# A change to a kernel

A Trainium2 kernel in raw Bass for eight cores. Each change is traced through the code before it is run; then its result is given, and at the end why.

## The inputs

From the reference program:

~~~python
D_MODEL = 1024
BATCH = 8
SEQ = 2048
DEPTH = 2
DEC_BATCH = 128
DEC_SEQ = 1
PAST_LEN = 8192
N_A_LAYERS = DEPTH // 2
N_B_LAYERS = DEPTH - N_A_LAYERS
CHUNK = 128
A_WIDTH = 2 * D_MODEL
A_GROUPS = 8
A_GROUP_DIM = A_WIDTH // A_GROUPS
HEAD_DIM = 64
N_HEADS = D_MODEL // HEAD_DIM
N_KV_HEADS = 4
GQA_GROUP = N_HEADS // N_KV_HEADS
WINDOW = 128
Q_BLOCK = 128
ROT_DIM = HEAD_DIM // 4
ROPE_THETA = 500000.0
EPS = 1e-5
BUF_LEN = min(WINDOW, PAST_LEN)
def setup_inputs(seed: int = 0) -> dict:
    key = jax.random.key(seed)
    ks = jax.random.split(key, 20)
    f32 = jnp.float32
    nrm = lambda k, shape, scale: jax.random.normal(k, shape, f32) * scale
    return {
        'x_prompt': nrm(ks[0], (BATCH, SEQ, D_MODEL), 1.0),
        'x_sample': nrm(ks[1], (DEC_BATCH, DEC_SEQ, D_MODEL), 1.0),
        'cache_k': nrm(ks[2], (DEC_BATCH, BUF_LEN, N_KV_HEADS, HEAD_DIM), 1.0),
        'cache_v': nrm(ks[3], (DEC_BATCH, BUF_LEN, N_KV_HEADS, HEAD_DIM), 1.0),
        'norm_a': 1.0 + nrm(ks[4], (N_A_LAYERS, D_MODEL), 0.1),
        'w_in_a': nrm(ks[5], (N_A_LAYERS, D_MODEL, 3 * A_WIDTH), D_MODEL ** -0.5),
        'v_norm_a': 1.0 + nrm(ks[6], (N_A_LAYERS, A_WIDTH), 0.1),
        'w_s_a': nrm(ks[7], (N_A_LAYERS, A_GROUPS, CHUNK, CHUNK), CHUNK ** -0.5),
        'b_s_a': 1.0 + nrm(ks[8], (N_A_LAYERS, A_GROUPS, CHUNK), 0.1),
        'w_out_a': nrm(ks[9], (N_A_LAYERS, A_WIDTH, D_MODEL), A_WIDTH ** -0.5),
        'kv_norm': 1.0 + nrm(ks[10], (D_MODEL,), 0.1),
        'w_kv': nrm(ks[11], (D_MODEL, 2 * N_KV_HEADS * HEAD_DIM), D_MODEL ** -0.5),
        'norm_b': 1.0 + nrm(ks[12], (N_B_LAYERS, D_MODEL), 0.1),
        'w_in_b': nrm(ks[13], (N_B_LAYERS, D_MODEL, 2 * N_HEADS * HEAD_DIM), D_MODEL ** -0.5),
        'sinks_b': nrm(ks[14], (N_B_LAYERS, N_HEADS), 1.0),
        'w_out_b': nrm(ks[15], (N_B_LAYERS, N_HEADS * HEAD_DIM, D_MODEL), (N_HEADS * HEAD_DIM) ** -0.5),
        'final_norm': 1.0 + nrm(ks[16], (D_MODEL,), 0.1),
    }
~~~

## The kernel

This version passes the check below. Parts that the changes do not touch are left out, as marked.

~~~python
import contextlib
import numpy as np
import concourse.bass as bass
import concourse.mybir as mybir
from concourse.bass_utils import run_bass_kernel_spmd
F32 = mybir.dt.float32
BF16 = mybir.dt.bfloat16
AF = mybir.ActivationFunctionType
ALU = mybir.AluOpType
AX = mybir.AxisListType
NCORES = 8
D = 1024
SEQ = 2048
NT = SEQ // 128
NS = 16
AW = 2048
EPS = 1e-5
NEG = -1.0e30
LN2 = 0.6931471805599453
class Region:
    def __init__(self, lo, hi):
        self.lo = lo
        self.hi = hi
    def take(self, n):
        at = self.lo
        self.lo += -(-n // 32) * 32
        assert self.lo <= self.hi, (self.lo, self.hi)
        return at
    def split(self, n):
        at = self.take(n)
        return Region(at, at + n)
class Count:
    def __init__(self, sem):
        self.sem = sem
        self.n = 0
    def up(self, ins):
        ins.then_inc(self.sem, 1)
        self.n += 1
        return self.n
def n_x(blk, c):
    return c + 1 if blk == 0 else 5 + (blk - 1) * 4 + c + 1
def n_v(blk, cb, c):
    return cb * 5 + c + 1 if blk == 0 else 20 + (blk - 1) * 16 + cb * 4 + c + 1
n_h = n_x
def n_cc(blk, cc):
    return blk * 16 + cc + 1
def n_z(blk, cc):
    return cc + 1 if blk == 0 else 17 + (blk - 1) * 16 + cc + 1
def n_o(blk, c, db):
    return 2 * c + db + 1 if blk == 0 else 10 + (blk - 1) * 8 + 2 * c + db + 1
def n_b(t):
    return 1 if t == 0 else 2 if t == NT else t + 2
def n_th(t, j):
    return 2 * (n_b(t) - 1) + j + 1
def y_n(t):
    return t + 1
SAMPLE_AT = {1: "tS", 2: "kS0", 3: "kS1", 4: "kS2", 5: "kS3", 6: "sS", 7: "pT", 8: "pm", 9: "oS", 10: "out0", 11: "out1"}
def build_program():
    nc = bass.Bass("TRN2", target_bir_lowering=False)
    V, S, G, P, SP = nc.vector, nc.scalar, nc.gpsimd, nc.tensor, nc.sync
    def din(name, shape):
        return nc.dram_tensor(name, list(shape), F32, kind="ExternalInput").ap()
    def dout(name, shape):
        return nc.dram_tensor(name, list(shape), F32, kind="ExternalOutput").ap()
# ... lines 65 to 95 left out
    nav = dout("nav", [NS, AW])
    h1s = nc.dram_tensor("h1s", [SEQ + 128, D], F32).ap()
    hTs = nc.dram_tensor("hTs", [NT, 128, D], BF16).ap()
    es = contextlib.ExitStack()
    with es:
        base = -(-nc.sbuf_base // 64) * 64
        top = nc.sbuf_top - 64
        es.enter_context(nc.sbuf_tensor("arena", [128, (nc.sbuf_top - base) // 128 * 32], F32))
        def sem(name):
            return es.enter_context(nc.semaphore(name))
        def sb(name, shape, dt, rg):
            n = 4 if dt == F32 else 2
            for s in shape[1:]:
                n *= s
            return nc.alloc_sbuf_tensor_at("sb_" + name, list(shape), dt, offset=rg.take(n))
        rg = Region(base, top)
        rc = rg.split(1408)
        WA = [None] * 12
# ... lines 114 to 117 left out
        bk = [es.enter_context(nc.psum_tensor(f"ps_bk{i}", [128, 512], F32)) for i in range(8)]
        bkT = [b[:].bitcast(BF16).rearrange("p (k t) -> p k t", k=8) for b in bk]
        identb = sb("identb", [128, 128], BF16, rc)
# ... lines 121 to 128 left out
        ssvs = sb("ssvs", [128, 4], F32, rc)
        sv4 = sb("sv4", [128, 4], F32, rc)
        rsv4 = sb("rsv4", [128, 4], F32, rc)
        ssv1 = sb("ssv1", [128, 1], F32, rc)
        tmv = sb("tmv", [128, 1], F32, rc)
        rsv = sb("rsv", [128, 1], F32, rc)
# ... lines 135 to 137 left out
        mhalf = sb("mhalf", [128, 4], F32, rc)
        hTsm = sb("hTsm", [128, 8, NS], BF16, rc)
        ra = Region(rg.lo, top)
        WO = [sb(f"WO{i}", [128, 16, 512], BF16, ra) for i in range(2)]
        wsTm = sb("wsTm", [128, 8, 128], BF16, ra)
        cmask = sb("cmask", [128, 128], BF16, ra)
        btile = sb("btile", [128, 8, 128], BF16, ra)
        bs0 = sb("bs0", [128, 8], F32, ra)
        w00 = sb("w00", [128, 8], F32, ra)
# ... lines 147 to 153 left out
        wsss = sb("wsss", [128, 8, NS], BF16, ra)
# ... lines 155 to 165 left out
        gvrow = wo1f[:, 0:AW]
        vf32 = wo1f[:, AW:2 * AW]
        WB = [WA[4], WA[5], WA[6], WA[7], WA[0]]
        WOB = [WA[8], WA[1]]
# ... lines 170 to 234 left out
        sSb = pD[:, 0:258].rearrange("p (a k) -> p a k", a=2)
        d_ident, d_ga, d_xss, d_gvrow, d_nav = (sem(n) for n in ("d_ident", "d_ga", "d_xss", "d_gvrow", "d_nav"))
        d_small = sem("d_small")
        d_xs = [sem(f"d_xs{i}") for i in range(2)]
        d_x0 = [sem(f"d_x0{i}") for i in range(4)]
        d_wa = [sem(f"d_wa{i}") for i in range(12)]
        d_wo = [sem(f"d_wo{i}") for i in range(2)]
        d_mix = sem("d_mix")
        d_hs = [sem(f"d_hs{i}") for i in range(2)]
        d_h1 = [sem(f"d_h1_{i}") for i in range(2)]
        d_h1s = sem("d_h1s")
        d_hTst = sem("d_hTst")
        d_hTb = [sem(f"d_hTb{i}") for i in range(3)]
# ... lines 248 to 254 left out
        pe_x, pe_v, pe_g, pe_u, pe_gs, pe_z, pe_o = (sem("pe_" + n) for n in ("x", "v", "g", "u", "gs", "z", "o"))
        act_sq, act_xn = sem("act_sq"), sem("act_xn")
        act_vsq, act_silu, act_vf = sem("act_vsq"), sem("act_silu"), sem("act_vf")
        pool_xm, pool_xr, pool_rv = sem("pool_xm"), sem("pool_xr"), sem("pool_rv")
        dve_xT, dve_v, dve_sv, dve_svm, dve_wss, dve_cm = (
            sem("dve_" + n) for n in ("xT", "v", "sv", "svm", "wss", "cm"))
        dve_y1, dve_zz, dve_h, dve_smp, dve_yTs, dve_nav = (sem("dve_" + n) for n in ("y1", "zz", "h", "smp", "yTs", "nav"))
# ... lines 262 to 276 left out
        w_in_v = w_in_a.rearrange("(k p) c -> p k c", p=128)
        w_out_v = w_out_a.rearrange("(k p) c -> p k c", p=128)
# ... lines 279 to 281 left out
        def sp_program():
            SP.dma_start(out=x0[0][:], in_=xp[0:128, :]).then_inc(d_x0[0], 16)
            SP.dma_start(out=gaT[:], in_=gaT_d[:, :]).then_inc(d_ga, 16)
            SP.dma_start(out=x0[1][:], in_=xp[128:256, :]).then_inc(d_x0[1], 16)
            SP.dma_start(out=x0[2], in_=xp[256:384, :]).then_inc(d_x0[2], 16)
            SP.dma_start(out=x0[3], in_=xp[384:512, :]).then_inc(d_x0[3], 16)
            SP.dma_start(out=hsA[0][0:NS, :], in_=xsm[:, :]).then_inc(d_xss, 16)
            SP.dma_start(out=gvrow[0:NS, :], in_=gv_row.partition_broadcast(NS)).then_inc(d_gvrow, 16)
            SP.dma_start(out=gvT[:], in_=gvT_d[:, :]).then_inc(d_small, 16)
            SP.dma_start(out=bs0[:], in_=bs0_d.partition_broadcast(128)).then_inc(d_small, 16)
            SP.dma_start(out=w00[:], in_=w00_d.partition_broadcast(128)).then_inc(d_small, 16)
            SP.dma_start(out=gkvT[:], in_=gkvT_d[:, :]).then_inc(d_small, 16)
            SP.dma_start(out=gbT[:], in_=gbT_d[:, :]).then_inc(d_small, 16)
            def store_hT(blk, c):
                SP.wait_ge(dve_hT, n_h(blk, c))
                SP.dma_start(out=hTs[blk * 4 + c], in_=wss[c][:].rearrange("p k t -> p (k t)")).then_inc(d_hTst, 16)
            for blk in range(4):
                if blk > 0:
                    store_hT(blk - 1, 2)
                    store_hT(blk - 1, 3)
                if blk == 0:
                    SP.wait_ge(dve_nav, 1)
                    SP.dma_start(out=nav[:, :], in_=vf32[0:NS, :]).then_inc(d_nav, 16)
                if blk < 3:
                    for c in range(2):
                        r0 = ((blk + 1) * 4 + c) * 128
                        SP.wait_ge(act_xn, n_x(blk, 2 + c))
                        SP.dma_start(out=xs[c][:], in_=xp[r0:r0 + 128, :]).then_inc(d_xs[c], 16)
                for c in range(2):
                    r0 = (blk * 4 + c) * 128
                    if blk == 0:
                        SP.wait_ge(pe_z, n_z(0, 16))
                        SP.wait_ge(act_xn, n_x(0, 4))
                    else:
                        SP.wait_ge(d_h1[c], nth(2 * blk))
# ... lines 317 to 339 left out
            def load_hT(t):
                if t >= 3:
                    SP.wait_ge(pe_b[4], n_b(t - 3))
                SP.dma_start(out=hTb[t % 3][:].rearrange("p k t -> p (k t)"), in_=hTs[t]).then_inc(d_hTb[t % 3], 16)
                if t >= 3:
                    SP.wait_ge(pool_rot, n_b(t - 3))
                SP.dma_start(out=rope[t % 3][:], in_=rope_d[t * 128:(t + 1) * 128, :]).then_inc(d_rope[t % 3], 16)
            def load_h1(t):
                if t >= 4:
                    SP.wait_ge(act_yn, y_n(t - 4))
                SP.dma_start(out=hsB[t % 4][:], in_=h1s[t * 128:(t + 1) * 128, :]).then_inc(d_hsB[t % 4], 16)
            def store_y(t):
                SP.wait_ge(pool_out, y_n(t))
                SP.dma_start(out=yp[t * 128:(t + 1) * 128, :], in_=yn[t % 2][:]).then_inc(d_y[t % 2], 16)
# ... lines 354 to 370 left out
            for t in range(NT + 2):
# ... lines 372 to 391 left out
                if t == 14:
                    SP.wait_ge(pool_yS, 1)
                    SP.dma_start(out=ysm[:, :], in_=hsS[0:NS, :]).then_inc(d_ys, 16)
            SP.wait_ge(d_nav, 16)
            SP.wait_ge(d_nkp, 32)
            SP.wait_ge(d_cpy, nth(2 * NS))
# ... lines 398 to 401 left out
        def pe_program():
            def x_T(blk, c):
                n = NS if c == 4 else 128
                P.wait_ge(act_xn, n_x(blk, c))
                if n_x(blk, c) == 1:
                    P.wait_ge(d_ident, 16)
                else:
                    P.wait_ge(dve_xT, n_x(blk, c) - 1)
                src = xsn[c % 2]
                for k in range(8):
                    ins = P.transpose(bkT[6][:, k, 0:n], src[0:n, k * 128:(k + 1) * 128], identb[0:n, 0:n])
                ins.then_inc(pe_x, 1)
            def v_part(blk, cb, c):
# ... lines 415 to 417 left out
                if blk == 0 and c == 0:
                    P.wait_ge(d_wa[4 + cb], 16)
                if blk > 0 and cb == 0:
                    P.wait_ge(dve_h, n_o(blk - 1, 2 + c // 2, c % 2))
                    if blk == 1 and c < 2:
                        P.wait_ge(dve_h, n_o(0, 4, c))
                if i > 4:
                    P.wait_ge(dve_v, i - 4)
                n = NS if c == 4 else 128
                pt = bk[(i - 1) % 4]
                for k in range(8):
                    lhs = xTs[:, k, :] if c == 4 else xT[:, k, c * 128:(c + 1) * 128]
                    ins = P.matmul(pt[0:n, :], lhs, WA[4 + cb][:, k, :], start=(k == 0), stop=(k == 7))
                ins.then_inc(pe_v, 1)
            def gate_up(blk, cc):
                co = (cc % 4) * 128
                wu, wg = WA[cc // 4], WA[8 + cc // 4]
                pg, pu = bk[cc % 2], bk[2 + cc % 2]
                if blk == 0 and cc % 4 == 0:
                    P.wait_ge(d_wa[8 + cc // 4], 16)
                if cc < 2:
                    P.wait_ge(dve_v, n_v(blk, 3, 4 if blk == 0 else 3))
                else:
                    P.wait_ge(act_silu, n_cc(blk, cc - 2) + (1 if blk else 0))
                for k in range(8):
                    ins = P.matmul(pg[:], wg[:, k, co:co + 128], xT[:, k, :], start=(k == 0), stop=(k == 7))
                ins.then_inc(pe_g, 1)
                if blk == 0 and cc % 4 == 0:
                    P.wait_ge(d_wa[cc // 4], 16)
                if cc >= 2:
                    P.wait_ge(dve_y1, n_cc(blk, cc - 2))
                for k in range(8):
                    ins = P.matmul(pu[:], wu[:, k, co:co + 128], xT[:, k, :], start=(k == 0), stop=(k == 7))
                ins.then_inc(pe_u, 1)
                if blk == 0:
                    for o, w in ((0, wg), (16 * NS, wu)):
# ... lines 454 to 457 left out
            def mix(blk, cc):
                pz = bk[4 + cc % 2]
                if cc == 0:
                    P.wait_ge(dve_wss, blk + 1)
                if cc >= 2:
                    P.wait_ge(dve_zz, n_cc(blk, cc - 2))
                for c in range(4):
                    ins = P.matmul(pz[:, c * 128:(c + 1) * 128], vraw[c][:, cc * 128:(cc + 1) * 128], wss[c][:, cc // 2, :],
                                   start=True, stop=True)
                ins.then_inc(pe_z, 1)
            def out_part(blk, c, db):
                i = n_o(blk, c, db)
                n = NS if c == 4 else 128
                pt = bk[(2 * c + db) % 4]
                if c < 2:
                    if 2 * c + db < 2:
                        P.wait_ge(act_silu, n_cc(blk, 15) + (1 if blk else 0))
                    else:
                        P.wait_ge(dve_y1, n_cc(blk, 15))
                else:
                    P.wait_ge(dve_h, i - 4)
                if blk == 0 and c == 0:
                    P.wait_ge(d_wo[db], 16)
                if c == 4 and db == 0:
                    P.wait_ge(dve_yTs, 1)
                for cc in range(16):
                    if c == 0 and db == 0:
                        P.wait_ge(pool_y, n_cc(blk, cc))
                    lhs = yTs[:, cc, :] if c == 4 else yT[:, cc, c * 128:(c + 1) * 128]
                    ins = P.matmul(pt[0:n, :], lhs, WO[db][:, cc, :], start=(cc == 0), stop=(cc == 15))
                ins.then_inc(pe_o, 1)
            def h_T(blk, c):
                i = n_h(blk, c)
                n = NS if c == 4 else 128
                P.wait_ge(act_hn, i)
                if i == 1:
                    P.wait_ge(act_silu, 17)
                    P.wait_ge(dve_smp, 3)
                else:
                    P.wait_ge(dve_hT, i - 1)
                for k in range(8):
                    ins = P.transpose(bkT[7][:, k, 0:n], hn[c % 2][0:n, k * 128:(k + 1) * 128], identb[0:n, 0:n])
                ins.then_inc(pe_h, 1)
            for blk in range(4):
# ... lines 502 to 521 left out
                if blk == 0:
                    P.wait_ge(dve_smp, 2)
                    P.wait_ge(dve_zz, n_cc(0, 14))
                    for cc in range(16):
                        ins = P.matmul(bk[4][:, cc * NS:(cc + 1) * NS], vraws[0:NS, cc * 128:(cc + 1) * 128],
                                       wsss[0:NS, cc // 2, :], start=True, stop=True)
                    ins.then_inc(pe_z, 1)
                for c in range(4):
                    out_part(blk, c, 0)
                    if blk < 3 and c != 1:
                        x_T(blk + 1, c)
                    out_part(blk, c, 1)
                    if blk < 3 and c == 0:
                        x_T(blk + 1, 1)
# ... lines 536 to 591 left out
            def k_T(t):
                P.wait_ge(pool_rot, n_b(t))
                P.wait_ge(act_kx, n_b(t))
                P.wait_ge(act_b2, n_b(t))
                if t == 0:
                    P.wait_ge(dve_hT, n_h(3, 3))
                for p in range(2):
                    ins = P.transpose(bkT[7][:, p, :], qk[t % 2][:, 16 + 2 * p:18 + 2 * p, :].rearrange("p h d -> p (h d)"), identb[:])
                ins.then_inc(pe_kT, 1)
            def q_T(t):
                P.wait_ge(pool_rot, n_b(t))
                P.wait_ge(act_b2, n_b(t))
                P.wait_ge(act_b1, n_b(t))
                P.wait_ge(dve_sg, n_th(NT if t == 0 else t, 0))
                for m in range(8):
                    ins = P.transpose(bkT[4][:, m, :], qk[t % 2][:, 2 * m:2 * m + 2, :].rearrange("p h d -> p (h d)"), identb[:])
                ins.then_inc(pe_qT, 1)
# ... lines 609 to 624 left out
            def p_T(s):
                P.wait_ge(act_e, s + 1)
                if s == 0:
                    P.wait_ge(dve_h, n_o(3, 3, 1))
                elif (s - 1) % 4 == 3:
                    P.wait_ge(act_PT, s // 4)
                else:
                    P.wait_ge(dve_PT, (s - 1) // 4 * 3 + (s - 1) % 4 + 1)
                for h in range(4):
                    for b in range(2):
                        ins = P.transpose(bkT[2][:, 2 * h + b, :], Pb[s % 2][:, h, b * 128:(b + 1) * 128], identb[:])
                ins.then_inc(pe_PT, 1)
# ... lines 637 to 652 left out
            def og_T(t):
                P.wait_ge(pool_og, 2 * t + 2)
                if t + 2 < NT:
                    P.wait_ge(act_b1, n_b(t + 2))
                if t > 0:
                    P.wait_ge(dve_add, 2 * (t - 1) + 1)
                for m in range(8):
                    ins = P.transpose(bkT[6][:, m, :], og[t % 2][:, m * 128:(m + 1) * 128], identb[:])
                ins.then_inc(pe_ogT, 1)
            def out(t, db):
                P.wait_ge(act_ogT, t + 1)
                if t == 0:
                    P.wait_ge(d_wa[8 if db == 0 else 1], 32)
                if db == 1:
                    if t + 2 < NT:
                        P.wait_ge(dve_qT, t + 3)
                    else:
                        P.wait_ge(dve_add, 2 * (t - 1) + 2)
                for m in range(8):
                    ins = P.matmul([pC, pA][db][:], ogT[t % 2][:, m, :], WOB[db][:, m, :], start=(m == 0), stop=(m == 7))
                ins.then_inc(pe_out, 1)
# ... lines 674 to 790 left out
            def x_norm(blk, c):
                n = NS if c == 4 else 128
                src = hsA[0] if c == 4 else x0[c] if blk == 0 else xs[c % 2]
                S.wait_ge(pool_xr, n_x(blk, c))
                S.activation(out=xsn[c % 2][0:n, :], in_=src[0:n, :], func=AF.Copy, scale=rsx[0:n, c % 2:c % 2 + 1]).then_inc(act_xn, 1)
# ... lines 796 to 811 left out
            def h_norm(blk, c):
                i = n_h(blk, c)
                n = NS if c == 4 else 128
                S.wait_ge(dve_h, n_o(blk, c, 1))
                if i > 2:
                    S.wait_ge(pe_h, i - 2)
                S.activation(out=hn[c % 2][0:n, :], in_=hsA[c % 2][0:n, :], func=AF.Square, accum_out=ssh[0:n, :]).then_inc(act_hsq, 1)
                S.wait_ge(pool_rs, i)
                S.activation(out=hn[c % 2][0:n, :], in_=hsA[c % 2][0:n, :], func=AF.Copy, scale=rsh[0:n, 0:1]).then_inc(act_hn, 1)
# ... lines 821 to 886 left out
            def tanh(t, j):
                n = NS if t == NT else 128
                S.wait_ge(pe_b[3 + j], n_b(t))
                if n_b(t) > 1:
                    S.wait_ge(dve_sg, n_th(t, j) - 2)
                S.activation(out=th[j][0:n, :], in_=pj[3 + j][0:n, :], func=AF.Tanh, scale=0.5).then_inc(act_th, 1)
            def exps(t, g):
                s = 4 * t + g
                S.wait_ge(dve_nm, s + 1)
                if s >= 2:
                    S.wait_ge(pe_PT, s - 1)
                for h in range(4):
                    ins = S.activation(out=Pb[s % 2][:, h, :], in_=Sm[s % 2][:, h, :], func=AF.Exp, scale=-1.0,
                                       bias=nm[t % 2][:, 4 * g + h:4 * g + h + 1])
                ins.then_inc(act_e, 1)
            def sink_e(t, half):
                hs = slice(8 * half, 8 * half + 8)
                S.wait_ge(pool_sm, 2 * t + half + 1)
                if t >= 2:
                    S.wait_ge(dve_den, 2 * (t - 2) + half + 1)
                S.activation(out=esk[t % 2][:, hs], in_=sm[t % 2][:, hs], func=AF.Exp).then_inc(act_es, 1)
            def y_sq(t):
                S.wait_ge(dve_add, 2 * t + 2)
                if t >= 2:
                    S.wait_ge(d_y[t % 2], nth(t // 2))
                S.activation(out=yn[t % 2][:], in_=hsB[t % 4][:], func=AF.Square, accum_out=ssy[:]).then_inc(act_ysq, 1)
            def y_norm(t):
                S.wait_ge(pool_yr, t + 1)
                S.activation(out=yn[t % 2][:], in_=hsB[t % 4][:], func=AF.Copy, scale=rsy[:, 0:1]).then_inc(act_yn, 1)
            def og_T(t):
                S.wait_ge(pe_ogT, t + 1)
                if t >= 2:
                    S.wait_ge(pe_out, 2 * (t - 2) + 2)
                S.activation(out=ogT[t % 2][:], in_=bkT[6], func=AF.Copy).then_inc(act_ogT, 1)
# ... lines 921 to 975 left out
        def dve_program():
            def x_T(blk, c):
                n = NS if c == 4 else 128
                dst = xTs[:] if c == 4 else xT[:, :, c * 128:(c + 1) * 128]
                V.wait_ge(pe_x, n_x(blk, c))
                if blk == 0 and c == 0:
                    V.wait_ge(d_ga, 16)
                V.tensor_tensor(out=dst, in0=bkT[6][:, :, 0:n], in1=gaT[:].unsqueeze(2).broadcast_to([128, 8, n]),
                                op=ALU.mult).then_inc(dve_xT, 1)
            def v_cast(blk, cb, c):
                i = n_v(blk, cb, c)
                cs = slice(cb * 512, (cb + 1) * 512)
                V.wait_ge(act_vsq, i)
                if c == 4:
                    V.tensor_copy(out=vraws[0:NS, cs], in_=bk[(i - 1) % 4][0:NS, :]).then_inc(dve_v, 1)
                else:
                    V.tensor_copy(out=vraw[c][:, cs], in_=bk[(i - 1) % 4][:]).then_inc(dve_v, 1)
            def zz(blk, cc):
                V.wait_ge(pe_z, n_z(blk, cc))
                if n_cc(blk, cc) > 2:
                    V.wait_ge(pool_y, n_cc(blk, cc) - 2)
                V.scalar_tensor_tensor(
                    out=zzb[cc % 2][:].rearrange("p (c i) -> p c i", c=4),
                    in0=bk[4 + cc % 2][:].rearrange("p (c i) -> p c i", c=4), scalar=gvT[:, cc:cc + 1],
                    in1=btile[:, cc // 2, :].unsqueeze(1).broadcast_to([128, 4, 128]),
                    op0=ALU.mult, op1=ALU.add).then_inc(dve_zz, 1)
            def h_add(blk, c, db):
                n = NS if c == 4 else 128
                hc = slice(db * 512, (db + 1) * 512)
                V.wait_ge(pe_o, n_o(blk, c, db))
                if db == 0:
                    if c == 4:
                        V.wait_ge(d_xss, 32)
                    else:
                        V.wait_ge(d_hs[c % 2], nth(2 * blk + c // 2 + 1))
                hb = hsA[0] if c == 4 else hsA[c % 2]
                V.tensor_tensor(out=hb[0:n, hc], in0=bk[(2 * c + db) % 4][0:n, :], in1=hb[0:n, hc],
                                op=ALU.add).then_inc(dve_h, 1)
            def h_T(blk, c):
                n = NS if c == 4 else 128
                V.wait_ge(pe_h, n_h(blk, c))
                dst = hTsm[:] if c == 4 else wss[c][:]
                V.tensor_copy(out=dst, in_=bkT[7][:, :, 0:n]).then_inc(dve_hT, 1)
            def fold(j):
                V.wait_ge(d_wa[(4, 5, 6, 7, 0)[j]], 32)
                if j == 0:
                    V.wait_ge(d_small, 80)
                for k in range(8):
                    gb, gk = gbT[:, k:k + 1], gkvT[:, k:k + 1]
                    w = WB[j]
                    if j == 0:
                        wq = w[:, k, 0:320].rearrange("p (x c) -> p x c", x=2)[:, :, 0:128]
                        V.tensor_scalar(out=wq, in0=wq, scalar1=gb, scalar2=None, op0=ALU.mult)
                        V.tensor_scalar(out=w[:, k, 128:160], in0=w[:, k, 128:160], scalar1=gk, scalar2=None, op0=ALU.mult)
                        ins = V.tensor_scalar(out=w[:, k, 288:512], in0=w[:, k, 288:512], scalar1=gk, scalar2=None, op0=ALU.mult)
                    elif j <= 2:
                        V.tensor_scalar(out=w[:, k, 0:384], in0=w[:, k, 0:384], scalar1=gb, scalar2=None, op0=ALU.mult)
                        ins = V.tensor_scalar(out=w[:, k, 384:512], in0=w[:, k, 384:512], scalar1=gk, scalar2=None, op0=ALU.mult)
                    else:
                        ins = V.tensor_scalar(out=w[:, k, :], in0=w[:, k, :], scalar1=gb, scalar2=None, op0=ALU.mult)
                ins.then_inc(dve_wg, 1)
            for blk in range(4):
                if blk == 0:
                    for c in range(5):
                        x_T(0, c)
                    for c in range(5):
                        v_cast(0, 0, c)
                    V.wait_ge(d_mix, 48)
                    V.tensor_tensor(out=wsTm[:], in0=wsTm[:], in1=cmask[:].unsqueeze(1).broadcast_to([128, 8, 128]),
                                    op=ALU.mult).then_inc(dve_cm, 1)
                    for cb in range(1, 4):
                        for c in range(5):
                            v_cast(0, cb, c)
                else:
                    for cb in range(4):
                        for c in range(4):
                            v_cast(blk, cb, c)
                            if cb == 0 and c == 3:
                                h_T(blk - 1, 4 if blk == 1 else 3)
                V.wait_ge(act_vsq, n_v(blk, 3, 4 if blk == 0 else 3))
                n = blk + 1 + (1 if blk else 0)
                V.reduce_sum(out=sv4[:], in_=ssv[:].rearrange("p (c b) -> p c b", c=4), axis=AX.X).then_inc(dve_sv, 1)
                V.wait_ge(dve_sv, n)
                V.tensor_scalar(out=sv4[:], in0=sv4[:], scalar1=1.0 / AW, scalar2=EPS, op0=ALU.mult,
                                op1=ALU.add).then_inc(dve_svm, 1)
                V.wait_ge(pool_rv, n)
                if blk == 0:
                    V.wait_ge(dve_cm, 1)
                if blk > 0:
                    V.wait_ge(d_hTst, nth(4 * blk))
                for c in range(4):
                    ins = V.tensor_scalar(out=wss[c][:], in0=wsTm[:], scalar1=rsv4[:, c:c + 1], scalar2=None, op0=ALU.mult)
                ins.then_inc(dve_wss, 1)
                if blk == 0:
                    V.reduce_sum(out=ssv1[0:NS, :], in_=ssvs[0:NS, :], axis=AX.X).then_inc(dve_sv, 1)
                    V.wait_ge(dve_sv, 2)
                    V.tensor_scalar(out=tmv[0:NS, :], in0=ssv1[0:NS, :], scalar1=1.0 / AW, scalar2=EPS, op0=ALU.mult,
                                    op1=ALU.add).then_inc(dve_svm, 1)
                    V.wait_ge(pool_rv, 2)
                    V.wait_ge(d_small, 80)
                    V.wait_ge(d_gvrow, 16)
                    V.tensor_tensor(out=wsss[0:NS], in0=identb[0:NS, 0:NS].unsqueeze(1).broadcast_to([NS, 8, NS]),
                                    in1=w00[0:NS].unsqueeze(2).broadcast_to([NS, 8, NS]), op=ALU.mult).then_inc(dve_smp, 1)
                    V.wait_ge(dve_smp, 1)
                    V.tensor_scalar(out=wsss[0:NS], in0=wsss[0:NS], scalar1=rsv[0:NS, 0:1], scalar2=None,
                                    op0=ALU.mult).then_inc(dve_smp, 1)
                    V.wait_ge(act_vf, 4)
                    V.scalar_tensor_tensor(out=vf32[0:NS, :], in0=vf32[0:NS, :], scalar=rsv[0:NS, 0:1], in1=gvrow[0:NS, :],
                                           op0=ALU.mult, op1=ALU.mult).then_inc(dve_nav, 1)
                for cc in range(16):
                    V.wait_ge(pe_u, n_cc(blk, cc))
                    V.wait_ge(act_silu, n_cc(blk, cc) + (1 if blk else 0))
                    V.tensor_tensor(out=yT[:, cc, :], in0=bk[2 + cc % 2][:], in1=sgb[cc % 2][:], op=ALU.mult).then_inc(dve_y1, 1)
                    if cc > 0:
                        zz(blk, cc - 1)
                    if blk == 3 and cc in (8, 12):
                        fold(cc // 4 - 2)
                zz(blk, 15)
                if blk == 0:
                    w = 16 * NS
                    v3 = lambda ap: ap.rearrange("p (c t) -> p c t", c=16)
                    V.wait_ge(act_silu, 17)
                    V.tensor_tensor(out=sgb[0][:, 0:w], in0=bk[7][:, w:2 * w], in1=sgb[0][:, 0:w], op=ALU.mult).then_inc(dve_smp, 1)
                    V.wait_ge(pe_z, n_z(0, 16))
                    V.wait_ge(pool_y, 15)
                    V.tensor_tensor(out=v3(zzb[0][:, 0:w]), in0=v3(bk[4][:, 0:w]),
                                    in1=gvT[:].unsqueeze(2).broadcast_to([128, 16, NS]), op=ALU.mult).then_inc(dve_smp, 1)
                    V.wait_ge(dve_smp, 4)
                    V.tensor_tensor(out=zzb[0][:, 0:w].rearrange("p (g r) -> p g r", g=8),
                                    in0=zzb[0][:, 0:w].rearrange("p (g r) -> p g r", g=8),
                                    in1=bs0[:].unsqueeze(2).broadcast_to([128, 8, 2 * NS]), op=ALU.add).then_inc(dve_smp, 1)
                    V.wait_ge(dve_smp, 5)
                    V.tensor_tensor(out=yTs[:].rearrange("p c t -> p (c t)"), in0=zzb[0][:, 0:w], in1=sgb[0][:, 0:w],
                                    op=ALU.mult).then_inc(dve_yTs, 1)
                for c in range(4):
                    h_add(blk, c, 0)
                    if blk < 3 and c != 1:
                        x_T(blk + 1, c)
                    h_add(blk, c, 1)
                    if blk < 3 and c == 0:
                        x_T(blk + 1, 1)
# ... lines 1117 to 1124 left out
            def gate(t, j):
                n = NS if t == NT else 128
                dst = sgS if t == NT else sg[t % 2]
                cs = slice(512 * j, 512 * j + 512)
                V.wait_ge(act_th, n_th(t, j))
                if 2 <= t < NT:
                    V.wait_ge(pool_sgr, 2 * (t - 2) + j + 1)
                V.scalar_tensor_tensor(out=dst[0:n, cs], in0=th[j][0:n, :], scalar=1.0, in1=pj[3 + j][0:n, :], op0=ALU.add,
                                       op1=ALU.mult).then_inc(dve_sg, 1)
            def k_T(t):
                V.wait_ge(pe_kT, t + 1)
                if t == 0:
                    V.wait_ge(pool_set, 1)
                if t >= 2:
                    V.wait_ge(pe_S, 4 * (t - 2) + 4)
                V.tensor_copy(out=kTr[:, :, t % 3, :], in_=bkT[7][:, 0:2, :]).then_inc(dve_kT, 1)
            def q_T(t):
                V.wait_ge(pe_qT, t + 1)
                if t >= 2:
                    V.wait_ge(pe_S, 4 * (t - 2) + 4)
                V.tensor_copy(out=qT[t % 2][:], in_=bkT[4]).then_inc(dve_qT, 1)
# ... lines 1146 to 1158 left out
            def p_T(s):
                V.wait_ge(pe_PT, s + 1)
                if s >= 2:
                    V.wait_ge(pe_PV, s - 1)
                V.tensor_copy(out=PTb[s % 2][:], in_=bkT[2]).then_inc(dve_PT, 1)
# ... lines 1164 to 1178 left out
            def add(t, db):
                hc = slice(db * 512, (db + 1) * 512)
                V.wait_ge(pe_out, 2 * t + db + 1)
                if db == 0:
                    V.wait_ge(d_hsB[t % 4], nth(t // 4 + 1))
                V.tensor_tensor(out=hsB[t % 4][:, hc], in0=[pC, pA][db][:], in1=hsB[t % 4][:, hc], op=ALU.add).then_inc(dve_add, 1)
# ... lines 1185 to 1246 left out
            V.tensor_scalar(out=sinkl[:], in0=sink[:], scalar1=LN2, scalar2=None, op0=ALU.add)
            V.tensor_scalar(out=sinkcn[:], in0=sinkc[:], scalar1=-1.0, scalar2=None, op0=ALU.mult).then_inc(dve_set, 1)
            for t in (0, NT):
                gate(t, 0)
# ... lines 1251 to 1279 left out
        def pool_program():
            def load_wa(i):
                G.dma_start(out=WA[i][:], in_=w_in_v[:, :, i * 512:(i + 1) * 512]).then_inc(d_wa[i], 16)
            def x_rs(blk, c):
                i = n_x(blk, c)
                n = NS if c == 4 else 128
                G.wait_ge(act_sq, i)
                col = slice(c % 2, c % 2 + 1)
                G.tensor_scalar(out=tmx[0:n, col], in0=ssx[0:n, col], scalar1=1.0 / D, scalar2=EPS, op0=ALU.mult,
                                op1=ALU.add).then_inc(pool_xm, 1)
                G.wait_ge(pool_xm, i)
                G.tensor_tensor(out=rsx[0:n, col], in0=tmx[0:n, col], in1=mhalf[0:n, 0:1], op=ALU.pow).then_inc(pool_xr, 1)
            def v_rs(blk):
                G.wait_ge(dve_svm, blk + 1 + (1 if blk else 0))
                G.tensor_tensor(out=rsv4[:], in0=sv4[:], in1=mhalf[:], op=ALU.pow).then_inc(pool_rv, 1)
            G.memset(mhalf[:], -0.5).then_inc(pool_c, 1)
            G.dma_start(out=identb[:], in_=ident_d[:, :]).then_inc(d_ident, 16)
            load_wa(4)
            load_wa(5)
            G.wait_ge(pool_c, 1)
            x_rs(0, 0)
            load_wa(6)
            x_rs(0, 1)
            load_wa(7)
            x_rs(0, 2)
            G.dma_start(out=cmask[:], in_=cmask_d[:, :]).then_inc(d_mix, 16)
            G.dma_start(out=wsTm[:].rearrange("p g i -> p (g i)"), in_=wsT_d[:, :]).then_inc(d_mix, 16)
            x_rs(0, 3)
            G.dma_start(out=btile[:].rearrange("p g i -> p (g i)"), in_=bs_d.partition_broadcast(128)).then_inc(d_mix, 16)
            load_wa(0)
            x_rs(0, 4)
            for i in (8, 1, 9, 2, 10, 3, 11):
                load_wa(i)
            G.dma_start(out=WO[0][:], in_=w_out_v[:, :, 0:512]).then_inc(d_wo[0], 16)
            v_rs(0)
            G.wait_ge(dve_svm, 2)
            G.tensor_tensor(out=rsv[0:NS, :], in0=tmv[0:NS, :], in1=mhalf[0:NS, 0:1], op=ALU.pow).then_inc(pool_rv, 1)
            G.wait_ge(d_nav, 16)
            G.dma_start(out=WO[1][:], in_=w_out_v[:, :, 512:1024]).then_inc(d_wo[1], 16)
            def h_rs(blk, c):
                i = n_h(blk, c)
                n = NS if c == 4 else 128
                G.wait_ge(act_hsq, i)
                G.tensor_scalar(out=msh[0:n, :], in0=ssh[0:n, :], scalar1=1.0 / D, scalar2=EPS, op0=ALU.mult,
                                op1=ALU.add).then_inc(pool_ms, 1)
                G.wait_ge(pool_ms, i)
                G.tensor_tensor(out=rsh[0:n, :], in0=msh[0:n, :], in1=mhalf[0:n, 0:1], op=ALU.pow).then_inc(pool_rs, 1)
            def mul_y(blk, cc):
                G.wait_ge(dve_zz, n_cc(blk, cc))
                G.tensor_tensor(out=yT[:, cc, :], in0=zzb[cc % 2][:], in1=yT[:, cc, :], op=ALU.mult).then_inc(pool_y, 1)
            for blk in range(4):
                if blk > 0:
                    v_rs(blk)
                if blk == 3:
                    G.wait_ge(pe_v, n_v(3, 3, 3))
                    for j in range(4):
                        G.dma_start(out=WB[j][:], in_=w_b_v[:, :, j * 512:(j + 1) * 512]).then_inc(d_wa[4 + j], 16)
                for cc in range(16):
                    if cc > 0:
                        mul_y(blk, cc - 1)
                    if blk < 3 and cc in (5, 9):
                        x_rs(blk + 1, cc // 4 - 1)
                    if blk == 3 and cc == 4:
                        G.wait_ge(pe_u, n_cc(3, 3))
                        G.dma_start(out=WB[4][:], in_=w_b_v[:, :, 2048:2560]).then_inc(d_wa[0], 16)
                        G.wait_ge(pe_g, n_cc(3, 3))
                        G.dma_start(out=WOB[0][:], in_=w_outb_v[:, :, 0:512]).then_inc(d_wa[8], 16)
                    if blk == 3 and cc == 8:
                        G.wait_ge(pe_u, n_cc(3, 7))
                        G.dma_start(out=WOB[1][:], in_=w_outb_v[:, :, 512:1024]).then_inc(d_wa[1], 16)
                mul_y(blk, 15)
                for c in range(4):
                    t = blk * 4 + c
                    if blk < 3 and c < 2:
                        x_rs(blk + 1, c + 2)
                    G.wait_ge(dve_h, n_o(blk, c, 1))
                    G.dma_start(out=h1s[t * 128:(t + 1) * 128, :], in_=hsA[c % 2][:]).then_inc(d_h1[c % 2], 16)
                    h_rs(blk, c)
                if blk == 0:
                    G.wait_ge(dve_h, n_o(0, 4, 1))
                    G.dma_start(out=h1s[SEQ:SEQ + NS, :], in_=hsA[0][0:NS, :]).then_inc(d_h1s, 16)
                    h_rs(0, 4)
            G.wait_ge(pe_o, n_o(3, 3, 1))
            G.memset(kTr[:, :, 2, :], 0.0)
            G.memset(va[2][:, :, 0:64], 0.0)
# ... lines 1365 to 1367 left out
            def rotary(t):
# ... lines 1369 to 1379 left out
                G.tensor_tensor(out=rA[0:n].rearrange("p x h d -> p (x h) d"), in0=x[0:n].rearrange("p (h d) -> p h d", d=8),
                                in1=rp[0:n, 0:8].unsqueeze(1).broadcast_to([n, 40, 8]), op=ALU.mult).then_inc(pool_ra, 1)
                for w in range(2):
                    G.tensor_tensor(out=rB[0:n, w], in0=x[0:n, 160 * w:160 * w + 160].rearrange("p (h d) -> p h d", d=8),
# ... lines 1384 to 1392 left out
            def sink_m(t, half):
                hs = slice(8 * half, 8 * half + 8)
                G.wait_ge(dve_nm, 4 * t + 2 * half + 2)
                if t >= 2:
                    G.wait_ge(act_es, 2 * (t - 2) + half + 1)
                G.tensor_tensor(out=sm[t % 2][:, hs], in0=nm[t % 2][:, hs], in1=sinkl[:, hs], op=ALU.add).then_inc(pool_sm, 1)
# ... lines 1399 to 1416 left out
            def y_rs(t):
                G.wait_ge(act_ysq, t + 1)
                G.tensor_scalar(out=msy[:], in0=ssy[:], scalar1=1.0 / D, scalar2=EPS, op0=ALU.mult, op1=ALU.add).then_inc(pool_ym, 1)
                G.wait_ge(pool_ym, t + 1)
                G.tensor_tensor(out=rsy[:], in0=msy[:], in1=mhalf[:, 0:1], op=ALU.pow).then_inc(pool_yr, 1)
            def y_out(t):
                G.wait_ge(act_yn, t + 1)
                if t == 0:
                    G.wait_ge(d_gf, 16)
                G.tensor_tensor(out=yn[t % 2][:], in0=yn[t % 2][:], in1=gfrow[:], op=ALU.mult).then_inc(pool_out, 1)
# ... lines 1427 to 1481 left out
    cmask = (j <= i).astype(np.float32)
# ... lines 1483 to 1489 left out
def _head_order():
    return np.array([4 * (2 * (c // 4) + half) + c % 4 for c in range(8) for half in range(2)])
_NC_CACHE = {}
def kernel(x_prompt, x_sample, cache_k, cache_v, norm_a, w_in_a, v_norm_a, w_s_a, b_s_a, w_out_a,
# ... lines 1494 to 1505 left out
    shared = dict(
# ... lines 1507 to 1511 left out
        w00=f(np.asarray(w_s_a)[0, :, 0, 0]), bs=f(np.asarray(b_s_a)[0].reshape(-1)),
        bs0=f(np.asarray(b_s_a)[0, :, 0]), sinks=f(np.asarray(sinks_b).reshape(-1)[ho]),
        sinkc=f(np.tile(np.asarray(sinks_b).reshape(-1)[ho].reshape(2, 8).T, (NS, 1))),
# ... lines 1515 to 1531 left out
    R = res.results
# ... lines 1533 to 1538 left out
    nav = np.concatenate([R[c]["nav"] for c in range(NCORES)]).reshape(1, 128, 1, AW).astype(np.float32)
    return (y_prompt, y_sample, nk_p, nv_p, nk_s, nv_s, nav)
~~~

## The check

Each version is built for the chip and then run in the instruction-level simulator with its race detector on. The run must end, and the outputs must be finite and agree with the reference within bounds. A version can fail by a data race, a semaphore race, a deadlock, NaN or inf, wrong values, a read of memory that it has not written, or a refusal by the build. The simulator fills memory that was never written with NaN and refuses most reads of bytes that still belong to an earlier tile.

## Change 1, to the kernel above

~~~diff
--- before.py
+++ after.py
@@ -47,6 +47,8 @@
 def n_z(blk, cc):
     return cc + 1 if blk == 0 else 17 + (blk - 1) * 16 + cc + 1
 def n_o(blk, c, db):
+    if blk == 0 and c < 2:
+        return 2 * db + c + 1
     return 2 * c + db + 1 if blk == 0 else 10 + (blk - 1) * 8 + 2 * c + db + 1
 def n_b(t):
     return 1 if t == 0 else 2 if t == NT else t + 2
@@ -238,6 +240,7 @@
         d_xs = [sem(f"d_xs{i}") for i in range(2)]
         d_x0 = [sem(f"d_x0{i}") for i in range(4)]
         d_wa = [sem(f"d_wa{i}") for i in range(12)]
+        d_wa8b, d_wa0b = sem("d_wa8b"), sem("d_wa0b")
         d_wo = [sem(f"d_wo{i}") for i in range(2)]
         d_mix = sem("d_mix")
         d_hs = [sem(f"d_hs{i}") for i in range(2)]
@@ -286,6 +289,7 @@
             SP.dma_start(out=x0[2], in_=xp[256:384, :]).then_inc(d_x0[2], 16)
             SP.dma_start(out=x0[3], in_=xp[384:512, :]).then_inc(d_x0[3], 16)
             SP.dma_start(out=hsA[0][0:NS, :], in_=xsm[:, :]).then_inc(d_xss, 16)
+            SP.wait_ge(d_wa[4], 16)
             SP.dma_start(out=gvrow[0:NS, :], in_=gv_row.partition_broadcast(NS)).then_inc(d_gvrow, 16)
             SP.dma_start(out=gvT[:], in_=gvT_d[:, :]).then_inc(d_small, 16)
             SP.dma_start(out=bs0[:], in_=bs0_d.partition_broadcast(128)).then_inc(d_small, 16)
@@ -300,13 +304,15 @@
                     store_hT(blk - 1, 2)
                     store_hT(blk - 1, 3)
                 if blk == 0:
-                    SP.wait_ge(dve_nav, 1)
-                    SP.dma_start(out=nav[:, :], in_=vf32[0:NS, :]).then_inc(d_nav, 16)
+                    SP.wait_ge(pe_v, n_v(0, 3, 4))
                 if blk < 3:
                     for c in range(2):
                         r0 = ((blk + 1) * 4 + c) * 128
                         SP.wait_ge(act_xn, n_x(blk, 2 + c))
                         SP.dma_start(out=xs[c][:], in_=xp[r0:r0 + 128, :]).then_inc(d_xs[c], 16)
+                if blk == 0:
+                    SP.wait_ge(dve_nav, 1)
+                    SP.dma_start(out=nav[:, :], in_=vf32[0:NS, :]).then_inc(d_nav, 16)
                 for c in range(2):
                     r0 = (blk * 4 + c) * 128
                     if blk == 0:
@@ -435,6 +441,8 @@
                 pg, pu = bk[cc % 2], bk[2 + cc % 2]
                 if blk == 0 and cc % 4 == 0:
                     P.wait_ge(d_wa[8 + cc // 4], 16)
+                if blk == 0 and cc == 2:
+                    P.wait_ge(d_wa8b, 16)
                 if cc < 2:
                     P.wait_ge(dve_v, n_v(blk, 3, 4 if blk == 0 else 3))
                 else:
@@ -444,6 +452,8 @@
                 ins.then_inc(pe_g, 1)
                 if blk == 0 and cc % 4 == 0:
                     P.wait_ge(d_wa[cc // 4], 16)
+                if blk == 0 and cc == 2:
+                    P.wait_ge(d_wa0b, 16)
                 if cc >= 2:
                     P.wait_ge(dve_y1, n_cc(blk, cc - 2))
                 for k in range(8):
@@ -466,7 +476,6 @@
                                    start=True, stop=True)
                 ins.then_inc(pe_z, 1)
             def out_part(blk, c, db):
-                i = n_o(blk, c, db)
                 n = NS if c == 4 else 128
                 pt = bk[(2 * c + db) % 4]
                 if c < 2:
@@ -475,7 +484,7 @@
                     else:
                         P.wait_ge(dve_y1, n_cc(blk, 15))
                 else:
-                    P.wait_ge(dve_h, i - 4)
+                    P.wait_ge(dve_h, n_o(blk, c - 2, db))
                 if blk == 0 and c == 0:
                     P.wait_ge(d_wo[db], 16)
                 if c == 4 and db == 0:
@@ -526,7 +535,15 @@
                         ins = P.matmul(bk[4][:, cc * NS:(cc + 1) * NS], vraws[0:NS, cc * 128:(cc + 1) * 128],
                                        wsss[0:NS, cc // 2, :], start=True, stop=True)
                     ins.then_inc(pe_z, 1)
-                for c in range(4):
+                if blk == 0:
+                    out_part(0, 0, 0)
+                    x_T(1, 0)
+                    out_part(0, 1, 0)
+                    out_part(0, 0, 1)
+                    x_T(1, 1)
+                    out_part(0, 1, 1)
+                    h_T(0, 0)
+                for c in range(2 if blk == 0 else 0, 4):
                     out_part(blk, c, 0)
                     if blk < 3 and c != 1:
                         x_T(blk + 1, c)
@@ -1034,15 +1051,28 @@
                     else:
                         ins = V.tensor_scalar(out=w[:, k, :], in0=w[:, k, :], scalar1=gb, scalar2=None, op0=ALU.mult)
                 ins.then_inc(dve_wg, 1)
+            def sample_v():
+                V.reduce_sum(out=ssv1[0:NS, :], in_=ssvs[0:NS, :], axis=AX.X).then_inc(dve_sv, 1)
+                V.wait_ge(dve_sv, 2)
+                V.tensor_scalar(out=tmv[0:NS, :], in0=ssv1[0:NS, :], scalar1=1.0 / AW, scalar2=EPS, op0=ALU.mult,
+                                op1=ALU.add).then_inc(dve_svm, 1)
+                V.wait_ge(pool_rv, 2)
+                V.wait_ge(d_small, 80)
+                V.wait_ge(d_gvrow, 16)
+                V.tensor_tensor(out=wsss[0:NS], in0=identb[0:NS, 0:NS].unsqueeze(1).broadcast_to([NS, 8, NS]),
+                                in1=w00[0:NS].unsqueeze(2).broadcast_to([NS, 8, NS]), op=ALU.mult).then_inc(dve_smp, 1)
+                V.wait_ge(dve_smp, 1)
+                V.tensor_scalar(out=wsss[0:NS], in0=wsss[0:NS], scalar1=rsv[0:NS, 0:1], scalar2=None,
+                                op0=ALU.mult).then_inc(dve_smp, 1)
+                V.wait_ge(act_vf, 4)
+                V.scalar_tensor_tensor(out=vf32[0:NS, :], in0=vf32[0:NS, :], scalar=rsv[0:NS, 0:1], in1=gvrow[0:NS, :],
+                                       op0=ALU.mult, op1=ALU.mult).then_inc(dve_nav, 1)
             for blk in range(4):
                 if blk == 0:
                     for c in range(5):
                         x_T(0, c)
                     for c in range(5):
                         v_cast(0, 0, c)
-                    V.wait_ge(d_mix, 48)
-                    V.tensor_tensor(out=wsTm[:], in0=wsTm[:], in1=cmask[:].unsqueeze(1).broadcast_to([128, 8, 128]),
-                                    op=ALU.mult).then_inc(dve_cm, 1)
                     for cb in range(1, 4):
                         for c in range(5):
                             v_cast(0, cb, c)
@@ -1058,36 +1088,25 @@
                 V.wait_ge(dve_sv, n)
                 V.tensor_scalar(out=sv4[:], in0=sv4[:], scalar1=1.0 / AW, scalar2=EPS, op0=ALU.mult,
                                 op1=ALU.add).then_inc(dve_svm, 1)
+                if blk == 0:
+                    V.wait_ge(d_mix, 48)
+                    V.tensor_tensor(out=wsTm[:], in0=wsTm[:], in1=cmask[:].unsqueeze(1).broadcast_to([128, 8, 128]),
+                                    op=ALU.mult).then_inc(dve_cm, 1)
+                    V.wait_ge(dve_cm, 1)
                 V.wait_ge(pool_rv, n)
-                if blk == 0:
-                    V.wait_ge(dve_cm, 1)
                 if blk > 0:
                     V.wait_ge(d_hTst, nth(4 * blk))
                 for c in range(4):
                     ins = V.tensor_scalar(out=wss[c][:], in0=wsTm[:], scalar1=rsv4[:, c:c + 1], scalar2=None, op0=ALU.mult)
                 ins.then_inc(dve_wss, 1)
-                if blk == 0:
-                    V.reduce_sum(out=ssv1[0:NS, :], in_=ssvs[0:NS, :], axis=AX.X).then_inc(dve_sv, 1)
-                    V.wait_ge(dve_sv, 2)
-                    V.tensor_scalar(out=tmv[0:NS, :], in0=ssv1[0:NS, :], scalar1=1.0 / AW, scalar2=EPS, op0=ALU.mult,
-                                    op1=ALU.add).then_inc(dve_svm, 1)
-                    V.wait_ge(pool_rv, 2)
-                    V.wait_ge(d_small, 80)
-                    V.wait_ge(d_gvrow, 16)
-                    V.tensor_tensor(out=wsss[0:NS], in0=identb[0:NS, 0:NS].unsqueeze(1).broadcast_to([NS, 8, NS]),
-                                    in1=w00[0:NS].unsqueeze(2).broadcast_to([NS, 8, NS]), op=ALU.mult).then_inc(dve_smp, 1)
-                    V.wait_ge(dve_smp, 1)
-                    V.tensor_scalar(out=wsss[0:NS], in0=wsss[0:NS], scalar1=rsv[0:NS, 0:1], scalar2=None,
-                                    op0=ALU.mult).then_inc(dve_smp, 1)
-                    V.wait_ge(act_vf, 4)
-                    V.scalar_tensor_tensor(out=vf32[0:NS, :], in0=vf32[0:NS, :], scalar=rsv[0:NS, 0:1], in1=gvrow[0:NS, :],
-                                           op0=ALU.mult, op1=ALU.mult).then_inc(dve_nav, 1)
                 for cc in range(16):
                     V.wait_ge(pe_u, n_cc(blk, cc))
                     V.wait_ge(act_silu, n_cc(blk, cc) + (1 if blk else 0))
                     V.tensor_tensor(out=yT[:, cc, :], in0=bk[2 + cc % 2][:], in1=sgb[cc % 2][:], op=ALU.mult).then_inc(dve_y1, 1)
                     if cc > 0:
                         zz(blk, cc - 1)
+                    if blk == 0 and cc == 1:
+                        sample_v()
                     if blk == 3 and cc in (8, 12):
                         fold(cc // 4 - 2)
                 zz(blk, 15)
@@ -1107,7 +1126,15 @@
                     V.wait_ge(dve_smp, 5)
                     V.tensor_tensor(out=yTs[:].rearrange("p c t -> p (c t)"), in0=zzb[0][:, 0:w], in1=sgb[0][:, 0:w],
                                     op=ALU.mult).then_inc(dve_yTs, 1)
-                for c in range(4):
+                if blk == 0:
+                    h_add(0, 0, 0)
+                    x_T(1, 0)
+                    h_add(0, 1, 0)
+                    h_add(0, 0, 1)
+                    x_T(1, 1)
+                    h_add(0, 1, 1)
+                    h_T(0, 0)
+                for c in range(2 if blk == 0 else 0, 4):
                     h_add(blk, c, 0)
                     if blk < 3 and c != 1:
                         x_T(blk + 1, c)
@@ -1302,20 +1329,18 @@
             x_rs(0, 1)
             load_wa(7)
             x_rs(0, 2)
+            G.dma_start(out=WA[8][:, :, 0:256], in_=w_in_v[:, :, 4096:4352]).then_inc(d_wa[8], 16)
+            G.dma_start(out=WA[0][:, :, 0:256], in_=w_in_v[:, :, 0:256]).then_inc(d_wa[0], 16)
+            x_rs(0, 3)
             G.dma_start(out=cmask[:], in_=cmask_d[:, :]).then_inc(d_mix, 16)
             G.dma_start(out=wsTm[:].rearrange("p g i -> p (g i)"), in_=wsT_d[:, :]).then_inc(d_mix, 16)
-            x_rs(0, 3)
             G.dma_start(out=btile[:].rearrange("p g i -> p (g i)"), in_=bs_d.partition_broadcast(128)).then_inc(d_mix, 16)
-            load_wa(0)
             x_rs(0, 4)
-            for i in (8, 1, 9, 2, 10, 3, 11):
+            G.dma_start(out=WA[8][:, :, 256:512], in_=w_in_v[:, :, 4352:4608]).then_inc(d_wa8b, 16)
+            G.dma_start(out=WA[0][:, :, 256:512], in_=w_in_v[:, :, 256:512]).then_inc(d_wa0b, 16)
+            for i in (9, 1, 10, 2, 11, 3):
                 load_wa(i)
             G.dma_start(out=WO[0][:], in_=w_out_v[:, :, 0:512]).then_inc(d_wo[0], 16)
-            v_rs(0)
-            G.wait_ge(dve_svm, 2)
-            G.tensor_tensor(out=rsv[0:NS, :], in0=tmv[0:NS, :], in1=mhalf[0:NS, 0:1], op=ALU.pow).then_inc(pool_rv, 1)
-            G.wait_ge(d_nav, 16)
-            G.dma_start(out=WO[1][:], in_=w_out_v[:, :, 512:1024]).then_inc(d_wo[1], 16)
             def h_rs(blk, c):
                 i = n_h(blk, c)
                 n = NS if c == 4 else 128
@@ -1328,15 +1353,20 @@
                 G.wait_ge(dve_zz, n_cc(blk, cc))
                 G.tensor_tensor(out=yT[:, cc, :], in0=zzb[cc % 2][:], in1=yT[:, cc, :], op=ALU.mult).then_inc(pool_y, 1)
             for blk in range(4):
-                if blk > 0:
-                    v_rs(blk)
+                v_rs(blk)
                 if blk == 3:
                     G.wait_ge(pe_v, n_v(3, 3, 3))
                     for j in range(4):
                         G.dma_start(out=WB[j][:], in_=w_b_v[:, :, j * 512:(j + 1) * 512]).then_inc(d_wa[4 + j], 16)
                 for cc in range(16):
+                    if blk == 0 and cc == 2:
+                        G.wait_ge(dve_svm, 2)
+                        G.tensor_tensor(out=rsv[0:NS, :], in0=tmv[0:NS, :], in1=mhalf[0:NS, 0:1], op=ALU.pow).then_inc(pool_rv, 1)
                     if cc > 0:
                         mul_y(blk, cc - 1)
+                    if blk == 0 and cc == 4:
+                        G.wait_ge(d_nav, 16)
+                        G.dma_start(out=WO[1][:], in_=w_out_v[:, :, 512:1024]).then_inc(d_wo[1], 16)
                     if blk < 3 and cc in (5, 9):
                         x_rs(blk + 1, cc // 4 - 1)
                     if blk == 3 and cc == 4:
~~~

### Trace

1. The diff, hunk by hunk:
   - `n_o` renumbers block 0, c < 2.
   - New semaphores `d_wa8b`, `d_wa0b`.
   - SP gains `SP.wait_ge(d_wa[4], 16)` before the `gvrow`, `gvT`, `bs0`, `w00`, `gkvT`, `gbT` loads.
   - SP's `nav` store moves after the `xs` loads, with a new `pe_v` wait before them.
   - `gate_up` waits on the half-load semaphores at cc == 2.
   - `out_part` waits `n_o(blk, c - 2, db)`. It touches banks 0 to 3.
   - PE and DVE reorder the first two token tiles of block 0 and add an explicit `h_T(0, 0)`, which uses bank 7.
   - DVE moves the sample v-norm into `sample_v()`, called at cc == 1. The mask multiply on `wsTm` moves after `dve_svm`.
   - Pool splits the loads of `WA[8]` and `WA[0]`, moves the `btile` load, moves `rsv` to cc == 2 and the `WO[1]` load to cc == 4.

2. Numbering. Block 0 gives n_o(0,0,0)=1, (0,1,0)=2, (0,0,1)=3, (0,1,1)=4, then 5 to 10 for c = 2 to 4. PE issues out parts as (0,0), (1,0), (0,1), (1,1), and DVE adds in the same order, so `pe_o` and `dve_h` both match. `h_norm(0,0)` waits for 3, which covers both halves of hsA[0]. `h_norm(0,1)` waits for 4, also both halves.

3. Banks. Is a bank reused before its reader finishes? (2,0) uses bank 0 and waits for 1; (2,1) uses bank 1 and waits for 3; (3,0) uses bank 2 and waits for 2; (3,1) uses bank 3 and waits for 4. Each is the `h_add` that read that bank. (4,0) uses bank 0 and waits for 5, the add of (2,0). For later blocks n_o(blk, c-2, db) equals the old i - 4. The banks hold.

4. Weights in the out parts. `if blk == 0 and c == 0: P.wait_ge(d_wo[db], 16)`: (0,0,0) waits for WO[0] before (0,1,0), and (0,0,1) waits for WO[1] before (0,1,1). The `pool_y` waits stand in (0,0,0), which is still first. Closed.

5. PE/DVE order. PE runs out(0,0,0), x_T(1,0), out(0,1,0), out(0,0,1), x_T(1,1), out(0,1,1), h_T(0,0), and DVE consumes in that order. `h_T(0,0)` needs `act_hn` 1, hence `dve_h` 3, produced earlier. The lines after the loop body's x_T are left out on both engines, so whether they already issue h_T(0,0) only at c = 1 cannot be shown; no fault is drawn from that.

6. Split weights. cc 0 and 1 read columns 0:256 of WA[8] and WA[0], waited by `d_wa[8]` and `d_wa[0]` at 16. cc = 2 reads 256:384 after `d_wa8b` and `d_wa0b`. The sources are 4096:4352 and 4352:4608, which equals 8 * 512 onward. `d_wa[8]` and `d_wa[0]` still get 16 each here, so the later waits for 32 keep their meaning. Each new semaphore has a single DMA, so reaching 16 means all data landed, as the Trainium skill's DMA page requires.

7. Does the moved `sample_v` deadlock? DVE at cc = 1 does y1, zz(0,0), then increments `dve_svm` to 2 and waits `pool_rv` 2. Pool at cc = 1 does mul_y(0,0), needing `dve_zz` 1, already issued. At cc = 2 it waits `dve_svm` 2 and raises `pool_rv` to 2. The cycle does not exist. `act_vf` 4 comes from the v stage, whose ACT lines are left out. Pool at cc = 4 does mul_y(0,3), then waits `d_nav` 16; SP needs `pe_v` 20, `act_xn` 4 and `dve_nav` 1, all reached by then. The `dve_sv`, `dve_svm` and `pool_rv` counts stay 1, 2, then 3 for block 1.

8. WO[1] aliasing. `gvrow` and `vf32` live in WO[1]. The load waits `d_nav`, which follows `dve_nav`, the last reader of `gvrow`; that closes it. The SP wait on `d_wa[4]` needs only Pool's first loads.

9. Waits that left with the removed DVE block. Before cc = 0, the old code held `V.wait_ge(pool_rv, 2)`, `V.wait_ge(d_small, 80)`, `V.wait_ge(d_gvrow, 16)` and `V.wait_ge(act_vf, 4)`. All now sit inside `sample_v`. Which instructions between the old and new place lean on them? At cc = 0: y1 reads bank 2 and sgb[0], covered by `pe_u` and `act_silu`. At cc = 1: y1, then `zz(blk, cc - 1)`, which is zz(0,0), and only then `sample_v()`.

10. zz(0,0) reads `scalar=gvT[:, cc:cc + 1]` and `btile`. `btile` is loaded under `d_mix`, and `V.wait_ge(d_mix, 48)` still precedes, so it is covered. `gvT` is written by `SP.dma_start(out=gvT[:], in_=gvT_d[:, :]).then_inc(d_small, 16)`. The waits in zz are `pe_z` 1 only, since n_cc(0,0) = 1 skips the `pool_y` wait. Does anything bring `d_small` to DVE indirectly?

11. Follow `pe_z` 1: mix(0,0) waits `dve_wss` 1 and reads vraw and wss. `dve_wss` follows `pool_rv` 1, `dve_cm` and `d_mix`. None waits on `d_small`. The printed waiters on it are `sample_v` and `fold(0)`, both later on DVE. SP waits on `pe_v`, `act_xn` and `dve_nav` do not tell DVE anything about the gvT DMA landing. SP's `d_wa[4]` wait orders the issue of the gvT load, not its completion; by the DMA page only the full semaphore count shows that data has landed. The partly left out ACT lines are not guessed at; no printed operand there uses the d_small tensors.

12. So the DMA write of `gvT` and the DVE read in zz(0,0) have no ordering between them. From zz(0,1) on, the `d_small` wait in `sample_v` covers it. In time the small load probably lands long before, so values would likely be right and memory not NaN; the race detector judges by ordering.

13. `bs0` and `w00` are read within or after `sample_v`, past the wait. `wsss` and `rsv` are also ordered there. The mask multiply is waited by `dve_cm` before the `wss` writes.

14. Forecast: one fault stands out. zz(0,0) reads `gvT` before DVE's first wait on `d_small`, since the wait moved behind it with `sample_v`. It exists on every schedule, and the detector should report a data race between the SP DMA and the DVE read. The remaining changes trace clean on the printed lines.

Verdict before the run: it fails with a data race (chance of passing: 6 in 100).

### Result

The version failed with a data race.

~~~text
RaceCondition: Single-core race (core 0)
READ(sb_gvT_57) without proper synchronization with prior op WRITE(sb_gvT_57) that updates d_small to 16, but this READ only waited on d_small >= 0. The prior op is SDMA packets on HWDGE queue of SP (qSPDynamicHW) engines 0,1,2,3,4,5,6,7,8,9,10,11,12,13,14,15 (#7 on engine 0).
Prior Instruction I-208 :  SP DMACopy out=[dt.float32@sb_gvT_57_set:[[16, 128], [1, 16]]] in=[dt.float32@gvT_set:[[16, 128], [1, 16]]] queue=qSPDynamicHW mode=Copy oob_is_err=True cce_op=AluOpType.bypass single_packet=False ant_dge_precooked=True  update:S[d_small]+=16
Current Instruction I-9788 : DVE TensorScalarPtr out=[dt.bfloat16@sb_sgz_101_set+1024:[[2048, 128], [1, 512]]] in=[dt.float32@ps_bk4_set:[[512, 128], [1, 512]], dt.float32@sb_gvT_57_set:[[16, 128], [1, 1]], dt.bfloat16@sb_btile_79_set:[[1024, 128], [0, 4], [1, 128]]] op0=AluOpType.mult reverse0=False op1=AluOpType.add reverse1=False apply_transpose=False is_tensor_scalar_addr=False is_scalar_tensor_tensor=True is_tensor_tensor_scan=False negate_second_output=False  update:S[dve_zz]++1
~~~

## Trying a fix

Steps 10 to 12 found this fault. Prior I-208 is the SP load of `gvT`, which updates `d_small`; current I-9788 is `zz(0, 0)`, reading bank 4 and `sb_gvT_57` and raising `dve_zz`. "Waited on d_small >= 0" means that no wait reached the DVE before `sample_v`.

~~~diff
--- before.py
+++ after.py
@@ -1009,4 +1009,6 @@
                     V.tensor_copy(out=vraw[c][:, cs], in_=bk[(i - 1) % 4][:]).then_inc(dve_v, 1)
             def zz(blk, cc):
+                if blk == 0 and cc == 0:
+                    V.wait_ge(d_small, 80)
                 V.wait_ge(pe_z, n_z(blk, cc))
                 if n_cc(blk, cc) > 2:
~~~

All five SP loads on `d_small` add 16, so 80 proves that `gvT` landed before the first `zz` reads it, and later DVE readers follow in queue order. The SP loads need only `d_wa[4]`, raised by a Pool load that waits for nothing here, so no cycle forms and no count changes. A second fault may lie in left-out ACT lines or in the reordered out parts, though the printed waits there trace clean. Chance of passing: 88 in 100.

The patched version passed the check.

The run confirms the cause and passes the check; the patched version was not run on a chip. The patch cures the fault and keeps the change. The first `zz` now also waits for `bs0`, `w00`, `gkvT` and `gbT`, because all five loads share the semaphore. The same wait ahead of `for cc in range(16)` in block 0 would also serve. The one in `sample_v` is now redundant.

## Why change 1 failed

The deciding rule is the Trainium skill's DMA page: only the full semaphore count shows that data has landed. Before the change, the `d_small` wait in the sample block stood ahead of `for cc in range(16)`, so every `zz` followed the load.

A chip lacks the ordering too: a late load would give `zz(0, 0)` stale scalars. How likely that is was not measured.

The trace in hindsight. The forecast was right, and by the right cause. Steps 9 to 12 decided it. Recounted, the `n_o` values 1 to 4, the bank waits 1, 3, 2, 4 and then 5, and the `pool_rv` counts 1, 2, 3 all hold. One statement is false: step 1 says that Pool moves the `btile` load, but that line stays between `x_rs(0, 3)` and `x_rs(0, 4)`; the `cmask` and `wsTm` loads are the ones that move behind `x_rs(0, 3)`. Nothing in the verdict turned on it. Step 5 left open whether the hidden lines issue `h_T(0, 0)` a second time; the result does not show it directly, though the patched version keeps that code and passes the check. Step 7 rested on left-out ACT lines for `act_vf`, and step 11 on left-out lines for other `d_small` waiters; the message's ">= 0" settles the latter.

To carry over. When a block of instructions moves later on an engine, list each semaphore wait inside it and check which instructions now ahead of it had relied on that wait, here the first `zz` on the `gvT` load.
